# A change to a kernel

A Trainium2 kernel in Tile for eight cores. Each change is traced through the code before it is run; then its result is given, and at the end why.

## The inputs

From the reference program:

~~~python
D_MODEL = 1024
BATCH = 1
SEQ = 1024
DEPTH = 1
MIX_WIDTH = D_MODEL
CONV_WIDTH = MIX_WIDTH // 2
CONV_GROUPS = 8
CONV_K = 3
RET_WIDTH = MIX_WIDTH - CONV_WIDTH
RET_HEADS = 4
RET_HEAD_DIM = RET_WIDTH // RET_HEADS
RET_CHUNK = 128
ROPE_BASE = 10000.0
D_FF = 4 * D_MODEL
NORM_EPS = 1e-6
IN_COLS = 3 * CONV_WIDTH + 4 * RET_WIDTH
kernel_name = "hymba_conv_retention_hybrid"
_drawn_inputs = setup_float32
def setup_float32(seed: int = 0) -> dict:
    key = jax.random.key(0)
    ks = jax.random.split(key, 11)
    f32 = jnp.float32
    x = jax.random.normal(ks[0], (BATCH, SEQ, D_MODEL), f32)
    norm1_g = 1.0 + 0.05 * jax.random.normal(ks[1], (D_MODEL,), f32)
    w_in = jax.random.normal(ks[2], (D_MODEL, IN_COLS), f32) * D_MODEL ** -0.5
    conv_w = jax.random.normal(ks[3], (CONV_K, CONV_WIDTH), f32) * CONV_K ** -0.5
    conv_norm_g = 1.0 + 0.05 * jax.random.normal(ks[4], (CONV_WIDTH,), f32)
    ret_norm_g = 1.0 + 0.05 * jax.random.normal(ks[5], (RET_WIDTH,), f32)
    w_out = jax.random.normal(ks[6], (MIX_WIDTH, D_MODEL), f32) * MIX_WIDTH ** -0.5
    norm2_g = 1.0 + 0.05 * jax.random.normal(ks[7], (D_MODEL,), f32)
    w_up = jax.random.normal(ks[8], (D_MODEL, D_FF), f32) * D_MODEL ** -0.5
    w_down = jax.random.normal(ks[9], (D_FF, D_MODEL), f32) * D_FF ** -0.5
    final_norm_g = 1.0 + 0.05 * jax.random.normal(ks[10], (D_MODEL,), f32)
    return {"x": x, "norm1_g": norm1_g, "w_in": w_in, "conv_w": conv_w,
            "conv_norm_g": conv_norm_g, "ret_norm_g": ret_norm_g, "w_out": w_out,
            "norm2_g": norm2_g, "w_up": w_up, "w_down": w_down,
            "final_norm_g": final_norm_g}
def setup_float32(seed=0):
    import zlib
    import numpy as np
    out = dict(_drawn_inputs(seed))
    spreads = {}
    factors = {'ret_norm_g': 3.195, 'conv_norm_g': 2.812}
    for name, (base, spread) in spreads.items():
        noise = np.random.default_rng([zlib.crc32(name.encode()), seed]).standard_normal(out[name].shape)
        drawn = base * np.exp(spread * noise) if base else spread * noise
        out[name] = __import__('jax').numpy.asarray(drawn.astype(out[name].dtype))
    for name, factor in factors.items():
        out[name] = (out[name] * factor).astype(out[name].dtype)
    return out
def setup_inputs():
    return {k: jnp.asarray(v).astype(jnp.bfloat16) for k, v in setup_float32(0).items()}
~~~

## The kernel

This version passes the check below.

~~~python
import numpy as np
import ml_dtypes
from concourse import mybir, bass
from concourse.libnrt import PhysicalAddress, get_dma_mask_from_physical, logical_to_physical_core_id
from concourse.kernels.custom_comms.operand import DstId, remote_transfer
BF = mybir.dt.bfloat16
F32 = mybir.dt.float32
AF = mybir.ActivationFunctionType
ALU = mybir.AluOpType
ET = mybir.EngineType
EPS = 1e-6
def input_shard_spec():
    return {
        "x": (None, "hbm", None),
        "w_up": (None, "hbm"),
        "w_down": (None, "hbm"),
        "final_norm_g": ("hbm",),
    }
def _tables():
    bf = lambda a: np.ascontiguousarray(a.astype(np.float32)).astype(ml_dtypes.bfloat16)
    ident = np.eye(128)
    swap = np.zeros((128, 128))
    for j in range(128):
        swap[(j + 64) % 128, j] = 1.0
    ones = np.full((128, 128), 1.0 / 128)
    blk = np.kron(np.eye(2), np.full((64, 64), 1.0 / 64))
    cst = bf(np.concatenate([ident, swap, ones, blk], axis=1))
    inv = 1.0 / (10000.0 ** (np.arange(64) / 64.0))
    cs = np.zeros((2, 128, 1024))
    for half in range(2):
        ang = inv[:, None] * (np.arange(512) + 512 * half)[None, :]
        cs[half, :, :512] = np.concatenate([np.cos(ang)] * 2, axis=0)
        cs[half, :, 512:] = np.concatenate([-np.sin(ang), np.sin(ang)], axis=0)
    dec = np.zeros((4, 128, 640))
    zeta = np.zeros((4, 128, 5), np.float32)
    r = np.arange(512)
    for h in range(4):
        lg = np.log(1.0 - 2.0 ** (-5.0 - h))
        f = r[None, :128] - np.arange(128)[:, None]
        dec[h, :, :128] = np.where(f >= 0, np.exp(lg * np.maximum(f, 0)), 0.0) * 128 ** -0.5
        dec[h, :, 128:] = np.exp(lg * (r - 511.0))[None, :]
        zeta[h, :, :4] = (np.exp(lg * (511.0 - r)) * 128 ** -0.5).reshape(4, 128).T
        zeta[h, :, 4] = np.exp(lg * 512.0)
    return cst, bf(cs.reshape(256, 1024)), bf(dec.reshape(512, 640)), zeta.reshape(512, 5)
def _phys(lg, arm):
    return logical_to_physical_core_id(lg, arm.node_id_4, trn_type="TRN2")
def _engines(arm, targets):
    base = arm.logical % 128 - arm.logical % 8
    me = arm.pa.phys
    phs = [_phys(base + t, arm) for t in targets]
    legal = [get_dma_mask_from_physical(me, p) for p in phs]
    per = 16 // len(targets)
    order = sorted(range(len(targets)), key=lambda i: bin(legal[i]).count("1"))
    taken, masks = 0, [0] * len(targets)
    narrow = 0
    for l in legal:
        if bin(l).count("1") < 16:
            narrow |= l
    for i in order:
        free = legal[i] & ~taken
        pick = [e for e in range(16) if free >> e & 1 and not narrow >> e & 1]
        pick += [e for e in range(16) if free >> e & 1 and narrow >> e & 1]
        if bin(legal[i]).count("1") < 16:
            pick = [e for e in range(16) if free >> e & 1]
        pick = pick[:per]
        masks[i] = sum(1 << e for e in pick)
        taken |= masks[i]
    return [(PhysicalAddress.from_phys(p), m) for p, m in zip(phs, masks)]
def _spread_engines(arm):
    me = arm.logical % 8
    base = arm.logical % 128 - me
    phs = [_phys(base + t, arm) for t in range(8)]
    legal = [get_dma_mask_from_physical(arm.pa.phys, p) for p in phs]
    far = 0xffff
    for l in legal:
        far &= l
    split = lambda m: [sum(1 << e for e in es) for es in zip(*[iter([e for e in range(16) if m >> e & 1])] * 2)]
    groups = {True: split(0xffff & ~far), False: split(far)}
    if any(len(g) != 4 for g in groups.values()):
        return _engines(arm, list(range(8)))
    masks = [groups[l == 0xffff][(t ^ me) % 4] for t, l in enumerate(legal)]
    if any(masks[a] & masks[b] for a in range(8) for b in range(a)):
        return _engines(arm, list(range(8)))
    return [(PhysicalAddress.from_phys(p), m) for p, m in zip(phs, masks)]
def _gather_masks(arm):
    base = arm.logical % 128 - arm.logical % 8
    return [get_dma_mask_from_physical(_phys(base + t, arm), _phys(base, arm)) for t in range(8)]
def _xfer(pa, mask, sem, src, dst):
    return remote_transfer(dst_ids=[DstId(rid=pa.rid, pnc=pa.pnc)], dma_engine_mask=mask,
                           remote_sem=sem.sem, src=src, dst=dst)
def kernel(tc, ins, outs):
    nc = tc.nc
    out = outs[0][0]
    x = ins["x"][0]
    cst_np, cs_np, dec_np, zeta_np = _tables()
    cst_d = nc.inline_tensor(cst_np, name="cst_d")
    cs_d = nc.inline_tensor(cs_np, name="cs_d")
    dec_d = nc.inline_tensor(dec_np, name="dec_d")
    zeta_d = nc.inline_tensor(zeta_np, name="zeta_d")
    PE, ACT, DVE, POOL, SP = nc.tensor, nc.scalar, nc.vector, nc.gpsimd, nc.sync
    SYNC = mybir.DependencyInfo(mybir.DependencyClass.Sync, mybir.DependencyReason.DATA)
    with tc.sbuf_pool(name="sb", bufs=1) as sb, tc.psum_pool(name="ps", bufs=8) as ps:
        def bank(name, dt=F32, w=512):
            return ps.tile([128, w], dt, name=name, tag="b")
        flow = []
        def bulk(out_, in_, depth=3, after=()):
            d = SP.dma_start(out=out_, in_=in_)
            if len(flow) >= depth:
                tc.add_manual_dep(d.ins, flow[-depth].ins.name, SYNC, reason="pace")
            for a in after:
                tc.add_manual_dep(d.ins, a.ins.name, SYNC, reason="pace")
            flow.append(d)
            return d
        xq = [sb.tile([128, 2, 1024], BF, name=f"xq{i}", tag="big4", bufs=4) for i in range(2)]
        xt = [xq[t // 2][:, t % 2, :] for t in range(4)]
        cst = sb.tile([128, 512], BF, name="cst")
        g1v = sb.tile([8, 128], BF, name="g1v")
        ACT.dma_start(out=g1v[:], in_=ins["norm1_g"][:].rearrange("(k p) -> k p", p=128))
        for t, q in enumerate((SP, SP, ACT, SP)):
            q.dma_start(out=xt[t], in_=x[128 * t:128 * t + 128, :])
        nc.scalar.preload_act_table_set("natural_log_exp_and_others")
        ident, swap, ones, blk = (cst[:, 128 * i:128 * i + 128] for i in range(4))
        sin = sb.tile([128, 128], BF, name="sin")
        halo = sb.tile([128, 2], BF, name="halo")
        YR = sb.tile([128, 8, 128], BF, name="YR")
        YC = sb.tile([128, 8, 128], BF, name="YC")
        xr = [sb.tile([128, 512], BF, name=f"xr{s}") for s in range(2)]
        u2P = sb.tile([128, 4, 256], BF, name="u2P")
        ss2P = sb.tile([128, 2], F32, name="ss2P")
        hP = [sb.tile([128, 4, 256], BF, name=f"hP{g}") for g in range(4)]
        PIECES = ((0, 0, 512), (1, 0, 256), (1, 256, 128), (1, 384, 128))
        gat = [sb.tile([128, 8, 257], F32, name="gat0"), sb.tile([128, 8, 259], F32, name="gat1")]
        SPAN = ((0, 257), (0, 129), (129, 193), (193, 259))
        SUM = (0, 0, 257, 258)
        warm = sb.tile([128, 512], BF, name="warm")
        DVE.memset(warm[:], 0.0)
        DVE.memset(cst[:, 0:128], 1.0)
        POOL.affine_select(out=cst[:, 0:128], in_=cst[:, 0:128], pattern=[[-1, 128]], compare_op=ALU.is_equal,
                           fill=0.0, base=0, channel_multiplier=1)
        DVE.memset(sin[:], 0.0)
        DVE.memset(halo[:], 0.0)
        eps = sb.tile([128, 1], F32, name="eps")
        DVE.memset(eps[:], EPS)
        pid = SP.partition_id()
        half = SP.snap(pid % 2, min_val=0, max_val=1)
        head = SP.snap(pid // 2, min_val=0, max_val=3)
        hc = SP.snap(head * 128, min_val=0, max_val=384)
        win = ins["w_in"][:].rearrange("(k p) c -> p k c", p=128)
        wz = {}
        wpair = {}
        def load_w(nm, j):
            if nm in "kv":
                wpair["q" if nm == "k" else "g"] = w2 = sb.tile([128, 2, 8, 128], BF, name="wz_" + nm, tag="big4", bufs=4)
                wz[nm] = w2[:, 0]
            elif nm in wpair:
                wz[nm] = wpair[nm][:, 1]
            else:
                wz[nm] = sb.tile([128, 8, 128], BF, name="wz_" + nm)[:]
            bulk(wz[nm], win[:, :, bass.ds(hc + j * 512, 128)], depth=4)
        vec = sb.tile([9, 128], BF, name="vec")
        cs = sb.tile([128, 1024], BF, name="cs")
        dec = sb.tile([128, 640], BF, name="dec")
        zeta = sb.tile([128, 5], F32, name="zeta")
        load_w("k", 4)
        load_w("q", 3)
        load_w("v", 5)
        SP.dma_start(out=cst[:, 128:512], in_=cst_d[:, 128:512])
        bulk(cs[:], cs_d[bass.ds(half * 128, 128), :], depth=4)
        SP.dma_start(out=zeta[:], in_=zeta_d[bass.ds(hc, 128), :])
        load_w("g", 6)
        bulk(dec[:], dec_d[bass.ds(hc, 128), :], depth=4)
        SP.dma_start(out=vec[0:4, :], in_=ins["norm2_g"][:].rearrange("(k p) -> k p", p=128)[bass.ds(half * 4, 4), :])
        SP.dma_start(out=vec[4:7, :], in_=ins["conv_w"][:, bass.ds(hc, 128)])
        SP.dma_start(out=vec[7:8, :], in_=ins["conv_norm_g"][:].rearrange("(a c) -> a c", a=1)[:, bass.ds(hc, 128)])
        SP.dma_start(out=vec[8:9, :], in_=ins["ret_norm_g"][:].rearrange("(a c) -> a c", a=1)[:, bass.ds(hc, 128)])
        load_w("cc", 1)
        load_w("ch", 2)
        load_w("cb", 0)
        wo = sb.tile([128, 8, 512], BF, name="wo")
        wov = ins["w_out"][:].rearrange("(k p) c -> p k c", p=128)
        for kk in (4, 0):
            bulk(wo[:, kk:kk + 4, :], wov[:, kk:kk + 4, bass.ds(half * 512, 512)], depth=2)
        gf = sb.tile([128, 512], BF, name="gf")
        with tc.collective(
            replica_groups=[list(range(8))], sems=15,
            shared_outs=[t[:] for t in (sin, halo, YR, YC, *xr, u2P, ss2P, *hP, *gat)],
        ) as cc:
            s_state, s_halo, s_yr, s_yc, s_x, s_u, s_ss = cc.sems[0:7]
            s_h, s_gat = cc.sems[7:11], cc.sems[11:15]
            def pair_send(src, dst, sem, first_only=False):
                for arm in tc.SwitchCoreId([ET.Pool], n=256):
                    me = arm.logical % 8
                    if first_only and me % 2:
                        cc.wait_inc(sem, 16, acquire=[dst])
                        continue
                    (pa, mask), = _engines(arm, [me ^ 1])
                    cc.remote_dma_fused([_xfer(pa, mask, sem, src, dst)])
                if not first_only:
                    cc.wait_inc(sem, 16, acquire=[dst])
            def spread(src, dst, sem):
                for arm in tc.SwitchCoreId([ET.Pool], n=256):
                    me = arm.logical % 8
                    cc.remote_dma_fused([
                        _xfer(pa, mask, sem, src[:, 128 * (t // 2):128 * (t // 2) + 128], dst[:, me, :])
                        for t, (pa, mask) in enumerate(_spread_engines(arm))])
                cc.wait_inc(sem, 16, acquire=[dst[:]])
            def rms_rstd(dst, ss, n, power=-0.5):
                t = sb.tile(list(ss.shape), F32, name="lnt", tag="lnt", bufs=4)
                ACT.activation(t[:], ss, AF.Ln, bias=eps[:], scale=1.0 / n)
                ACT.activation(dst, t[:], AF.Exp, scale=power)
            xT = sb.tile([128, 8, 512], BF, name="xT", tag="big8", bufs=1)
            ss1 = sb.tile([128, 4], F32, name="ss1")
            rs = sb.tile([128, 4], F32, name="rs")
            def square(t, eng):
                junk = sb.tile([128, 1024], BF, name="junk", tag="t2", bufs=4)
                if eng is ACT:
                    ACT.activation(junk[:], xt[t], AF.Square, accum_out=ss1[:, t:t + 1])
                else:
                    DVE.tensor_tensor_reduce(junk[:], xt[t], xt[t], 1.0, 0.0, ALU.mult, ALU.add, accum_out=ss1[:, t:t + 1])
            def z_rows(z, nm, c0, w):
                for k in range(8):
                    PE.matmul(z, lhsT=wz[nm][:, k, :], rhs=xT[:, k, c0:c0 + w], start=(k == 0), stop=(k == 7))
            def z_tile(nm):
                z = bank("z" + nm)
                z_rows(z[:], nm, 0, 512)
                return z
            def halves(nm, between):
                z = bank("z" + nm)
                z_rows(z[:, 0:256], nm, 0, 256)
                between()
                z_rows(z[:, 256:512], nm, 256, 256)
                return z
            def zcopy(z, nm):
                zb = sb.tile([128, 512], BF, name="zb" + nm, tag="zb", bufs=2)
                ACT.copy(zb[:], z[:])
                return zb
            def swapped(zb, nm):
                sw = bank("sw" + nm)
                PE.matmul(sw[:], lhsT=swap, rhs=zb[:], start=True, stop=True)
                return sw
            def rotate(zb, sw, nm, eng):
                a = sb.tile([128, 512], BF, name="ra" + nm)
                b = sb.tile([128, 512], BF, name="rb" + nm)
                rot = sb.tile([128, 512], BF, name="rr" + nm)
                eng.tensor_tensor(a[:], zb[:], csr[:, 0:512], ALU.mult)
                DVE.tensor_tensor(b[:], sw[:], csr[:, 512:1024], ALU.mult)
                DVE.tensor_tensor(rot[:], a[:], b[:], ALU.add)
                return rot
            def group_sq(src, nm, c0, w):
                sq = sb.tile([128, w], BF, name="sq" + nm, tag="sqg", bufs=3)
                ACT.activation(sq[:], src[:, c0:c0 + w], AF.Square)
                return sq
            def group_rstd(dst, sq, mat, nm, c0, w):
                ms = bank("ms" + nm)
                PE.matmul(ms[:, 0:w], lhsT=mat, rhs=sq[:], start=True, stop=True)
                l = sb.tile([128, w], F32, name="l" + nm, tag="lg", bufs=2)
                ACT.activation(l[:], ms[:, 0:w], AF.Ln, bias=eps[:])
                ACT.activation(dst[:, c0:c0 + w], l[:], AF.Exp, scale=-0.5)
            f32t = lambda nm: sb.tile([128, 512], F32, name=nm, tag="f", bufs=5)
            bft = lambda nm: sb.tile([128, 512], BF, name=nm)
            with tc.manual_schedule(engines={ET.PE, ET.DVE, ET.Activation}):
                wp = bank("wp")
                for i in range(5):
                    PE.matmul(wp[:], lhsT=warm[:, 0:128], rhs=warm[:], start=True, stop=True)
                square(0, ACT)
                for t in range(4):
                    n = 5
                    tp, tq = bank("tp", BF, 1024), bank("tq", BF, 1024)
                    for k in range(8):
                        PE.transpose((tp if k < n else tq)[:, 128 * k:128 * k + 128], xt[t][:, 128 * k:128 * k + 128], ident)
                    if t == 0:
                        gp = bank("gp", BF, 1024)
                        PE.transpose(gp[:, 0:8], g1v[:], cst[0:8, 0:8])
                        g1T = sb.tile([128, 8], F32, name="g1T")
                        DVE.tensor_copy(g1T[:], gp[:, 0:8])
                    tv = tp[:].rearrange("p (k r) -> p k r", k=8)
                    c = slice(128 * t, 128 * t + 128)
                    DVE.tensor_tensor(xT[:, 0:n, c], tv[:, 0:n, :], g1T[:, 0:n].rearrange("p (k a) -> p k a", a=1).broadcast_to([128, n, 128]), ALU.mult)
                    for k in range(n, 8):
                        ACT.activation(xT[:, k, c], tq[:, 128 * k:128 * k + 128], AF.Copy, scale=g1T[:, k:k + 1])
                square(1, ACT)
                square(2, DVE)
                square(3, DVE)
                rms_rstd(rs[:], ss1[:], 1024)
                rh = sb.tile([128, 4], BF, name="rh")
                rl0 = sb.tile([128, 4], BF, name="rl0")
                DVE.tensor_copy(rh[:], rs[:])
                DVE.tensor_tensor(rl0[:], rs[:], rh[:], ALU.subtract)
                zk = halves("k", lambda: None)
                zbk = zcopy(zk, "k")
                rsb = sb.tile([128, 512], F32, name="rsb")
                zq = z_tile("q")
                rbp = bank("rbp")
                for t in range(4):
                    for i, p in enumerate((rh, rl0)):
                        PE.matmul(rbp[:, 128 * t:128 * t + 128], lhsT=p[:, t:t + 1].broadcast_to([128, 128]), rhs=ident, start=(i == 0), stop=(i == 1))
                ACT.copy(rsb[:], rbp[:])
                csr = sb.tile([128, 1024], BF, name="csr", tag="t2", bufs=4)
                DVE.tensor_tensor(csr[:].rearrange("p (j r) -> p j r", j=2), cs[:].rearrange("p (j r) -> p j r", j=2),
                                  rsb[:].rearrange("p (j r) -> p j r", j=1).broadcast_to([128, 2, 512]), ALU.mult)
                zbq = zcopy(zq, "q")
                zv = bank("zv")
                for t in range(4):
                    for k in range(8):
                        PE.matmul(zv[:, 128 * t:128 * t + 128], lhsT=xT[:, k, 128 * t:128 * t + 128], rhs=wz["v"][:, k, :],
                                  start=(k == 0), stop=(k == 7))
                    if t == 1:
                        swk = swapped(zbk, "k")
                kr = rotate(zbk, swk, "k", DVE)
                swq = swapped(zbq, "q")
                qr = rotate(zbq, swq, "q", POOL)
                rsb2 = sb.tile([128, 512], F32, name="rsb2")
                POOL.tensor_tensor(rsb2[:], rsb[:], rsb[:], ALU.mult)
                v = sb.tile([128, 4, 128], BF, name="v")
                for t in range(4):
                    ACT.activation(v[:, t, :], zv[:, 128 * t:128 * t + 128], AF.Copy, scale=rs[:, t:t + 1])
                vps = bank("vps", BF, 1024)
                PE.transpose(vps[:, 0:9], vec[:], cst[0:9, 0:9])
                vt = sb.tile([128, 9], F32, name="vt")
                DVE.tensor_copy(vt[:], vps[:, 0:9])
                taps = sb.tile([128, 3, 128], BF, name="taps")
                for j in range(3):
                    ACT.activation(taps[:, j, :], ident, AF.Copy, scale=vt[:, 4 + j:5 + j])
                kz = sb.tile([128, 4, 128], BF, name="kz")
                def key_rows():
                    kt = bank("kt", BF, 1024)
                    for t in range(4):
                        PE.transpose(kt[:, 128 * t:128 * t + 128], kr[:, 128 * t:128 * t + 128], ident)
                    DVE.tensor_tensor(kz[:], kt[:, 0:512].rearrange("p (t d) -> p t d", t=4),
                                      zeta[:, 0:4].rearrange("p (t a) -> p t a", a=1).broadcast_to([128, 4, 128]), ALU.mult)
                zg = halves("g", key_rows)
                zgs, ga, ge, gl, gd = f32t("zgs"), f32t("ga"), f32t("ge"), f32t("gl"), f32t("gd")
                DVE.tensor_tensor(zgs[:], zg[:], rsb[:], ALU.mult)
                st = bank("st")
                for i in (3, 0, 1, 2):
                    for t in range(i + 1):
                        PE.matmul(st[:, 128 * i:128 * i + 128], lhsT=kz[:, t, :], rhs=v[:, t, :], start=(t == 0), stop=(t == i))
                sout = sb.tile([128, 128], BF, name="sout")
                ACT.activation(sout[:], st[:, 384:512], AF.Copy, scale=zeta[:, 4:5])
                sc_in = sb.tile([128, 3, 128], BF, name="sc_in")
                ACT.copy(sc_in[:].rearrange("p t e -> p (t e)"), st[:, 0:384])
                sc = bank("sc")
                for i in range(4):
                    PE.matmul(sc[:, 128 * i:128 * i + 128], lhsT=kr[:, 128 * i:128 * i + 128], rhs=qr[:, 128 * i:128 * i + 128], start=True, stop=True)
                sm = sb.tile([128, 4, 128], BF, name="sm")
                DVE.tensor_tensor(sm[:], sc[:].rearrange("p (t r) -> p t r", t=4),
                                  dec[:, 0:128].rearrange("p (a r) -> p a r", a=1).broadcast_to([128, 4, 128]), ALU.mult)
                qy = bft("qy")
                POOL.tensor_tensor(qy[:], qr[:], dec[:, 128:640], ALU.mult)
                pair_send(sout[:], sin[:], s_state, first_only=True)
                for arm in tc.SwitchCoreId([ET.Pool], n=256):
                    me = arm.logical % 8
                    targets = [me, me ^ 1]
                    cc.remote_dma_fused([
                        _xfer(pa, mask, s_x, xt[me // 2][:, 512 * (t % 2):512 * (t % 2) + 512], xr[me % 2][:])
                        for t, (pa, mask) in zip(targets, _engines(arm, targets))])
                cc.wait_inc(s_x, 16, acquire=[xr[0][:], xr[1][:]])
                ACT.activation(ga[:], zgs[:], AF.Abs)
                ACT.activation(ge[:], ga[:], AF.Exp, scale=-1.0)
                ACT.activation(gl[:], ge[:], AF.Ln, bias=1.0)
                zcc = z_tile("cc")
                ccb = sb.tile([128, 512], F32, name="ccb")
                DVE.tensor_tensor(ccb[:], zcc[:], rsb2[:], ALU.mult)
                DVE.scalar_tensor_tensor(gd[:], zgs[:], 0.0, gl[:], ALU.min, ALU.subtract)
                o = bank("o")
                PE.matmul(o[:], lhsT=sin[:], rhs=qy[:], start=True, stop=False)
                for i in range(4):
                    c = slice(128 * i, 128 * i + 128)
                    if i:
                        PE.matmul(o[:, c], lhsT=sc_in[:, i - 1, :], rhs=qy[:, c], start=False, stop=False)
                    PE.matmul(o[:, c], lhsT=v[:, i, :], rhs=sm[:, i, :], start=False, stop=(i == 3))
                sqr = group_sq(o, "r", 0, 512)
                gs = bft("gs")
                ACT.activation(gs[:], gd[:], AF.Exp)
                sg = bft("sg")
                rr = bft("rr")
                zch = bank("zch")
                u = sb.tile([128, 512], BF, name="u")
                uh = sb.tile([128, 2], BF, name="uh")
                z_rows(zch[:, 256:512], "ch", 256, 256)
                group_rstd(rr, sqr, ones, "r", 0, 512)
                zch2 = bank("zch2")
                z_rows(zch2[:, 0:256], "ch", 0, 256)
                DVE.tensor_tensor(u[:, 256:512], zch[:, 256:512], ccb[:, 256:512], ALU.mult)
                DVE.tensor_copy(uh[:], u[:, 510:512])
                pair_send(uh[:], halo[:], s_halo, first_only=True)
                DVE.tensor_tensor(sg[:], zgs[:], gs[:], ALU.mult)
                DVE.tensor_tensor(u[:, 0:256], zch2[:, 0:256], ccb[:, 0:256], ALU.mult)
                yr0, yr = bft("yr0"), bft("yr")
                DVE.scalar_tensor_tensor(yr0[:], o[:], vt[:, 8:9], rr[:], ALU.mult, ALU.mult)
                yr_i = DVE.tensor_tensor(yr[:], yr0[:], sg[:], ALU.mult)
                spread(yr, YR, s_yr)
                CB = ((0, 256), (256, 256))
                zcb = [bank(f"zcb{i}") for i in range(2)]
                z_rows(zcb[0][:, 0:128], "cb", 0, 128)
                cv, cvh = bank("cv"), bank("cvh")
                for j in (2, 1, 0):
                    PE.matmul(cv[:, 2:512], lhsT=taps[:, j, :], rhs=u[:, j:j + 510], start=(j == 2), stop=(j == 0))
                PE.matmul(cvh[:, 0:2], lhsT=taps[:, 2, :], rhs=u[:, 0:2], start=True, stop=False)
                PE.matmul(cvh[:, 0:2], lhsT=taps[:, 0, :], rhs=halo[:], start=False, stop=False)
                PE.matmul(cvh[:, 0:1], lhsT=taps[:, 1, :], rhs=halo[:, 1:2], start=False, stop=False)
                PE.matmul(cvh[:, 1:2], lhsT=taps[:, 1, :], rhs=u[:, 0:1], start=False, stop=True)
                cr = sb.tile([128, 512], F32, name="cr")
                DVE.tensor_tensor(cr[:, 2:512], cv[:, 2:512], rsb[:, 2:512], ALU.mult)
                DVE.tensor_tensor(cr[:, 0:2], cvh[:, 0:2], rsb[:, 0:2], ALU.mult)
                z_rows(zcb[0][:, 128:256], "cb", 128, 128)
                z_rows(zcb[1][:, 0:256], "cb", 256, 256)
                po = [bank(f"po{i}") for i in range(4)]
                pc = lambda c: po[c][:, 0:256]
                def residual(c):
                    for q in range(2):
                        PE.matmul(pc(c)[:, 128 * q:128 * q + 128], lhsT=xr[q][:, 128 * c:128 * c + 128], rhs=ident, start=(q == 0), stop=False)
                def out_ret(c):
                    for h in range(4):
                        PE.matmul(pc(c), lhsT=wo[:, 4 + h, 128 * c:128 * c + 128], rhs=YR[:, 2 * h:2 * h + 2, :], start=False, stop=False)
                yc0, rc, yc = bft("yc0"), bft("rc"), bft("yc")
                for i, (c0, w) in enumerate(CB):
                    DVE.tensor_tensor(yc0[:, c0:c0 + w], zcb[i][:, 0:w], cr[:, c0:c0 + w], ALU.mult)
                    sq = sb.tile([128, w], BF, name=f"sqc{i}")
                    DVE.tensor_tensor(sq[:], yc0[:, c0:c0 + w], yc0[:, c0:c0 + w], ALU.mult)
                    group_rstd(rc, sq, blk, f"c{i}", c0, w)
                    if i == 0:
                        for c in range(4):
                            residual(c)
                for c0, w in CB:
                    yc_i = DVE.scalar_tensor_tensor(yc[:, c0:c0 + w], yc0[:, c0:c0 + w], vt[:, 7:8], rc[:, c0:c0 + w], ALU.mult, ALU.mult)
                spread(yc, YC, s_yc)
                for c in range(4):
                    out_ret(c)
                hb = sb.tile([128, 4, 256], BF, name="hb")
                u2 = sb.tile([128, 4, 256], BF, name="u2")
                for c in range(4):
                    for h in range(4):
                        PE.matmul(pc(c), lhsT=wo[:, h, 128 * c:128 * c + 128], rhs=YC[:, 2 * h:2 * h + 2, :], start=False, stop=(h == 3))
                    DVE.tensor_scalar(u2[:, c, :], pc(c), vt[:, c:c + 1], None, ALU.mult)
                    ACT.copy(hb[:, c, :], pc(c))
            wu = [sb.tile([128, 8, 512], BF, name=f"wu{g}", tag="big8" if g == 3 else f"wu{g}", bufs=1) for g in range(4)]
            wuv = ins["w_up"][:].rearrange("(k p) c -> p k c", p=128)
            wdv = ins["w_down"][:].rearrange("(f p) c -> p f c", p=128)
            wd = [sb.tile([128, 4, 512], BF, name=f"wd{i}", tag="big4" if i >= 4 else f"wd{i}", bufs=4 if i >= 4 else 1) for i in range(8)]
            def load_up(g, own, after=()):
                if own:
                    bulk(wu[g][:, 0:4, :], wuv[:, bass.ds(half * 4, 4), 512 * g:512 * g + 512], depth=2, after=after)
                else:
                    bulk(wu[g][:, 4:8, :], wuv[:, bass.ds(4 - half * 4, 4), 512 * g:512 * g + 512], depth=2, after=after)
            def load_down(i, after=()):
                off = half * 16 + 4 * i if i < 4 else 16 - half * 16 + 4 * (i - 4)
                bulk(wd[i][:], wdv[:, bass.ds(off, 4), :], depth=2, after=after)
            load_up(0, True)
            load_up(1, True)
            load_up(0, False, after=(yc_i,))
            load_up(1, False)
            load_up(2, True)
            load_up(2, False)
            load_up(3, True)
            load_up(3, False)
            for i in range(8):
                load_down(i)
            bulk(gf[:], ins["final_norm_g"][:].rearrange("(a c) -> a c", a=1).broadcast_to([128, 512]))
            pair_send(u2[:], u2P[:], s_u)
            hO = [sb.tile([128, 4, 256], BF, name=f"hO{g}", tag="t2", bufs=4) for g in range(4)]
            pu = {}
            def up(b, ks):
                if b not in pu:
                    pu[b] = bank("pu")
                for j in range(2):
                    f = 256 * (b % 2) + 128 * j
                    for k in ks:
                        PE.matmul(pu[b][:, 256 * j:256 * j + 256], lhsT=wu[b // 2][:, k, f:f + 128],
                                  rhs=(u2 if k < 4 else u2P)[:, k % 4, :], start=(k == 0 and j == 0), stop=(k == 7 and j == 1))
            def relu2(b):
                rl = sb.tile([128, 512], BF, name="rl", tag="rl", bufs=3)
                ACT.activation(rl[:], pu[b][:], AF.Relu)
                j = 2 * (b % 2)
                DVE.tensor_tensor(hO[b // 2][:, j:j + 2, :].rearrange("p j r -> p (j r)"), rl[:], rl[:], ALU.mult)
                if b % 2:
                    pair_send(hO[b // 2][:], hP[b // 2][:], s_h[b // 2])
            for b in range(4):
                up(b, range(4))
            hT = bank("hT", BF, 1024)
            for s in range(2):
                for c in range(4):
                    PE.transpose(hT[:, 512 * s + 128 * c:512 * s + 128 * c + 128], hb[:, c, 128 * s:128 * s + 128], ident)
            for b in range(4):
                up(b, range(4, 8))
                relu2(b)
            hres = sb.tile([128, 1024], BF, name="hres")
            DVE.tensor_copy(hres[:], hT[:])
            ss2 = sb.tile([128, 2], F32, name="ss2")
            for s in range(2):
                junk2 = sb.tile([128, 512], BF, name="junk2", tag="junk", bufs=2)
                ACT.activation(junk2[:], hres[:, 512 * s:512 * s + 512], AF.Square, accum_out=ss2[:, s:s + 1])
            pair_send(ss2[:], ss2P[:], s_ss)
            tot2 = sb.tile([128, 2], F32, name="tot2")
            DVE.tensor_tensor(tot2[:], ss2[:], ss2P[:], ALU.add)
            r2 = sb.tile([128, 2], F32, name="r2")
            rms_rstd(r2[:], tot2[:], 1024, power=-1.0)
            for b in range(4, 8):
                up(b, range(8))
                relu2(b)
            fin = [ET.Pool, ET.SP, ET.Activation, ET.DVE]
            def down(i):
                s, c0, w = PIECES[i]
                pd = bank("pd")
                for f in range(8):
                    src = hO[f] if f < 4 else hP[f - 4]
                    for j in range(4):
                        PE.matmul(pd[:, 0:w], lhsT=src[:, j, 128 * s:128 * s + 128], rhs=wd[f][:, j, c0:c0 + w],
                                  start=(f == 0 and j == 0), stop=(f == 7 and j == 3))
                hf = sb.tile([128, w], F32, name=f"hf{i}")
                DVE.scalar_tensor_tensor(hf[:], pd[:, 0:w], r2[:, s:s + 1], hres[:, 512 * s + c0:512 * s + c0 + w], ALU.mult, ALU.add)
                fo = gat[s][:, 0, :]
                a, b = SPAN[i]
                junk3 = sb.tile([128, 512], BF, name="junk3", tag="junk", bufs=2)
                ACT.activation(junk3[:, 0:w], hf[:], AF.Square, accum_out=fo[:, SUM[i]:SUM[i] + 1])
                DVE.tensor_tensor(fo[:, 1 + c0 // 2:1 + (c0 + w) // 2].bitcast(BF), hf[:], gf[:, c0:c0 + w], ALU.mult)
                for arm in tc.SwitchCoreId([ET.Pool], n=256):
                    me = arm.logical % 8
                    masks = _gather_masks(arm)
                    if me == 0:
                        cc.wait_inc(s_gat[i], sum(bin(m).count("1") for m in masks[1:]), acquire=[gat[s][:, 1:8, a:b]])
                        continue
                    pa = PhysicalAddress.from_phys(_phys(arm.logical % 128 - me, arm))
                    cc.remote_dma_fused([_xfer(pa, masks[me], s_gat[i], fo[:, a:b], gat[s][:, me, a:b])])
            def finish(s, ids):
                for arm in tc.SwitchCoreId(fin, n=256):
                    if arm.logical % 8:
                        continue
                    t4 = sb.tile([128, 4], F32, name="t4", tag="t4", bufs=2)
                    by_core = gat[s][:].rearrange("p (r m) a -> p r m a", m=2)
                    DVE.tensor_tensor(t4[:], by_core[:, :, 0, 0], by_core[:, :, 1, 0], ALU.add)
                    if len(ids) > 1:
                        t4b = sb.tile([128, 4], F32, name="t4b")
                        DVE.tensor_reduce(t4b[:], by_core[:, :, :, 257:259], mybir.AxisListType.XY, ALU.add)
                        DVE.tensor_tensor(t4[:], t4[:], t4b[:], ALU.add)
                    r4 = sb.tile([128, 4], F32, name="r4", tag="r4", bufs=2)
                    rms_rstd(r4[:], t4[:], 1024)
                    for p in range(4):
                        ft = sb.tile([128, 2, 512], BF, name="ft", tag="f", bufs=5)
                        for m in ((0, 1), (1, 2)) if p == 0 else ((0, 2),):
                            DVE.tensor_scalar(ft[:, m[0]:m[1], :], gat[s][:, 2 * p + m[0]:2 * p + m[1], 1:257].bitcast(BF),
                                              r4[:, p:p + 1], None, ALU.mult)
                            SP.dma_start(out=out[512 * s + 128 * p:512 * s + 128 * p + 128, 512 * m[0]:512 * m[1]].rearrange("r (m c) -> r m c", c=512),
                                         in_=ft[:, m[0]:m[1], :])
            down(0)
            down(1)
            finish(0, (0,))
            down(2)
            down(3)
            finish(1, (1, 2, 3))
~~~

## The check

Each version is built for the chip and then run in the instruction-level simulator with its race detector on. The run must end, and the outputs must be finite and agree with the reference within bounds. A version can fail by a data race, a semaphore race, a deadlock, NaN or inf, wrong values, a read of memory that it has not written, or a refusal by the build. The simulator fills memory that was never written with NaN and refuses most reads of bytes that still belong to an earlier tile. Tile gives a tile its slot at its first write; tiles of one tag take their slots in the order in which the code first writes them, while other ready work may be reordered; a deadlock over slots is found when the kernel is built.

## Change 1, to the kernel above

~~~diff
--- before.py
+++ after.py
@@ -41,7 +41,8 @@
         dec[h, :, 128:] = np.exp(lg * (r - 511.0))[None, :]
         zeta[h, :, :4] = (np.exp(lg * (511.0 - r)) * 128 ** -0.5).reshape(4, 128).T
         zeta[h, :, 4] = np.exp(lg * 512.0)
-    return cst, bf(cs.reshape(256, 1024)), bf(dec.reshape(512, 640)), zeta.reshape(512, 5)
+    every = np.kron(np.ones((4, 4)), np.eye(32)).astype(np.float32)
+    return cst, bf(cs.reshape(256, 1024)), bf(dec.reshape(512, 640)), zeta.reshape(512, 5), every
 def _phys(lg, arm):
     return logical_to_physical_core_id(lg, arm.node_id_4, trn_type="TRN2")
 def _engines(arm, targets):
@@ -85,6 +86,10 @@
 def _gather_masks(arm):
     base = arm.logical % 128 - arm.logical % 8
     return [get_dma_mask_from_physical(_phys(base + t, arm), _phys(base, arm)) for t in range(8)]
+def _gather_to_blocks(arm):
+    m = _gather_masks(arm)[arm.logical % 8]
+    es = [e for e in range(16) if m >> e & 1]
+    return [sum(1 << e for e in es[q::4]) for q in range(4)]
 def _xfer(pa, mask, sem, src, dst):
     return remote_transfer(dst_ids=[DstId(rid=pa.rid, pnc=pa.pnc)], dma_engine_mask=mask,
                            remote_sem=sem.sem, src=src, dst=dst)
@@ -92,11 +97,12 @@
     nc = tc.nc
     out = outs[0][0]
     x = ins["x"][0]
-    cst_np, cs_np, dec_np, zeta_np = _tables()
+    cst_np, cs_np, dec_np, zeta_np, every_np = _tables()
     cst_d = nc.inline_tensor(cst_np, name="cst_d")
     cs_d = nc.inline_tensor(cs_np, name="cs_d")
     dec_d = nc.inline_tensor(dec_np, name="dec_d")
     zeta_d = nc.inline_tensor(zeta_np, name="zeta_d")
+    every_d = nc.inline_tensor(every_np, name="every_d")
     PE, ACT, DVE, POOL, SP = nc.tensor, nc.scalar, nc.vector, nc.gpsimd, nc.sync
     SYNC = mybir.DependencyInfo(mybir.DependencyClass.Sync, mybir.DependencyReason.DATA)
     with tc.sbuf_pool(name="sb", bufs=1) as sb, tc.psum_pool(name="ps", bufs=8) as ps:
@@ -126,12 +132,10 @@
         YC = sb.tile([128, 8, 128], BF, name="YC")
         xr = [sb.tile([128, 512], BF, name=f"xr{s}") for s in range(2)]
         u2P = sb.tile([128, 4, 256], BF, name="u2P")
-        ss2P = sb.tile([128, 2], F32, name="ss2P")
+        ss2P = sb.tile([128, 5], F32, name="ss2P")
         hP = [sb.tile([128, 4, 256], BF, name=f"hP{g}") for g in range(4)]
-        PIECES = ((0, 0, 512), (1, 0, 256), (1, 256, 128), (1, 384, 128))
-        gat = [sb.tile([128, 8, 257], F32, name="gat0"), sb.tile([128, 8, 259], F32, name="gat1")]
-        SPAN = ((0, 257), (0, 129), (129, 193), (193, 259))
-        SUM = (0, 0, 257, 258)
+        gatA = sb.tile([128, 8, 257], F32, name="gatA")
+        gatB = [sb.tile([128, 8, 65], F32, name=f"gatB{t}") for t in range(4)]
         warm = sb.tile([128, 512], BF, name="warm")
         DVE.memset(warm[:], 0.0)
         DVE.memset(cst[:, 0:128], 1.0)
@@ -181,12 +185,14 @@
         for kk in (4, 0):
             bulk(wo[:, kk:kk + 4, :], wov[:, kk:kk + 4, bass.ds(half * 512, 512)], depth=2)
         gf = sb.tile([128, 512], BF, name="gf")
+        gfq = sb.tile([128, 128], BF, name="gfq")
+        every = sb.tile([128, 128], F32, name="every")
         with tc.collective(
-            replica_groups=[list(range(8))], sems=15,
-            shared_outs=[t[:] for t in (sin, halo, YR, YC, *xr, u2P, ss2P, *hP, *gat)],
+            replica_groups=[list(range(8))], sems=16,
+            shared_outs=[t[:] for t in (sin, halo, YR, YC, *xr, u2P, ss2P, *hP, gatA, *gatB)],
         ) as cc:
             s_state, s_halo, s_yr, s_yc, s_x, s_u, s_ss = cc.sems[0:7]
-            s_h, s_gat = cc.sems[7:11], cc.sems[11:15]
+            s_h, s_gat = cc.sems[7:11], cc.sems[11:16]
             def pair_send(src, dst, sem, first_only=False):
                 for arm in tc.SwitchCoreId([ET.Pool], n=256):
                     me = arm.logical % 8
@@ -457,6 +463,9 @@
             for i in range(8):
                 load_down(i)
             bulk(gf[:], ins["final_norm_g"][:].rearrange("(a c) -> a c", a=1).broadcast_to([128, 512]))
+            for q in range(4):
+                SP.dma_start(out=gfq[32 * q:32 * q + 32, :], in_=ins["final_norm_g"][128 * q:128 * q + 128].rearrange("(a c) -> a c", a=1).broadcast_to([32, 128]))
+            SP.dma_start(out=every[:], in_=every_d[:, :])
             pair_send(u2[:], u2P[:], s_u)
             hO = [sb.tile([128, 4, 256], BF, name=f"hO{g}", tag="t2", bufs=4) for g in range(4)]
             pu = {}
@@ -477,74 +486,107 @@
                     pair_send(hO[b // 2][:], hP[b // 2][:], s_h[b // 2])
             for b in range(4):
                 up(b, range(4))
-            hT = bank("hT", BF, 1024)
-            for s in range(2):
-                for c in range(4):
-                    PE.transpose(hT[:, 512 * s + 128 * c:512 * s + 128 * c + 128], hb[:, c, 128 * s:128 * s + 128], ident)
+            hT, hq = bank("hT", BF, 1024), bank("hq")
+            for c in range(4):
+                PE.transpose(hT[:, 128 * c:128 * c + 128], hb[:, c, 0:128], ident)
+            for t in range(4):
+                for q in range(4):
+                    PE.matmul(hq[32 * q:32 * q + 32, 128 * t:128 * t + 128], lhsT=hb[:, q, 128 + 32 * t:160 + 32 * t], rhs=ident,
+                              start=True, stop=True, tile_position=(0, 32 * q))
             for b in range(4):
                 up(b, range(4, 8))
                 relu2(b)
             hres = sb.tile([128, 1024], BF, name="hres")
-            DVE.tensor_copy(hres[:], hT[:])
-            ss2 = sb.tile([128, 2], F32, name="ss2")
+            DVE.tensor_copy(hres[:, 0:512], hT[:, 0:512])
+            DVE.tensor_copy(hres[:, 512:1024], hq[:])
+            ss2 = sb.tile([128, 5], F32, name="ss2")
             for s in range(2):
                 junk2 = sb.tile([128, 512], BF, name="junk2", tag="junk", bufs=2)
-                ACT.activation(junk2[:], hres[:, 512 * s:512 * s + 512], AF.Square, accum_out=ss2[:, s:s + 1])
+                if s == 0:
+                    ACT.activation(junk2[:], hres[:, 0:512], AF.Square, accum_out=ss2[:, 0:1])
+                for t in range(4 * s):
+                    ACT.activation(junk2[:, 128 * t:128 * t + 128], hres[:, 512 + 128 * t:640 + 128 * t], AF.Square, accum_out=ss2[:, 1 + t:2 + t])
             pair_send(ss2[:], ss2P[:], s_ss)
-            tot2 = sb.tile([128, 2], F32, name="tot2")
+            tot2 = sb.tile([128, 5], F32, name="tot2")
             DVE.tensor_tensor(tot2[:], ss2[:], ss2P[:], ALU.add)
-            r2 = sb.tile([128, 2], F32, name="r2")
-            rms_rstd(r2[:], tot2[:], 1024, power=-1.0)
+            r2 = sb.tile([128, 5], F32, name="r2")
+            rms_rstd(r2[:, 0:1], tot2[:, 0:1], 1024, power=-1.0)
             for b in range(4, 8):
                 up(b, range(8))
                 relu2(b)
             fin = [ET.Pool, ET.SP, ET.Activation, ET.DVE]
-            def down(i):
-                s, c0, w = PIECES[i]
+            hs = [*hO, *hP]
+            def rows(pd, fo, w, r2s, h, g):
+                hf = sb.tile([128, w], F32, name="hf", tag=f"hf{w}", bufs=2)
+                DVE.scalar_tensor_tensor(hf[:], pd, r2s, h, ALU.mult, ALU.add)
+                junk3 = sb.tile([128, 512], BF, name="junk3", tag="junk", bufs=2)
+                ACT.activation(junk3[:, 0:w], hf[:], AF.Square, accum_out=fo[:, 0:1])
+                DVE.tensor_tensor(fo[:, 1:1 + w // 2].bitcast(BF), hf[:], g, ALU.mult)
+            def down_first():
                 pd = bank("pd")
                 for f in range(8):
-                    src = hO[f] if f < 4 else hP[f - 4]
                     for j in range(4):
-                        PE.matmul(pd[:, 0:w], lhsT=src[:, j, 128 * s:128 * s + 128], rhs=wd[f][:, j, c0:c0 + w],
-                                  start=(f == 0 and j == 0), stop=(f == 7 and j == 3))
-                hf = sb.tile([128, w], F32, name=f"hf{i}")
-                DVE.scalar_tensor_tensor(hf[:], pd[:, 0:w], r2[:, s:s + 1], hres[:, 512 * s + c0:512 * s + c0 + w], ALU.mult, ALU.add)
-                fo = gat[s][:, 0, :]
-                a, b = SPAN[i]
-                junk3 = sb.tile([128, 512], BF, name="junk3", tag="junk", bufs=2)
-                ACT.activation(junk3[:, 0:w], hf[:], AF.Square, accum_out=fo[:, SUM[i]:SUM[i] + 1])
-                DVE.tensor_tensor(fo[:, 1 + c0 // 2:1 + (c0 + w) // 2].bitcast(BF), hf[:], gf[:, c0:c0 + w], ALU.mult)
+                        PE.matmul(pd[:], lhsT=hs[f][:, j, 0:128], rhs=wd[f][:, j, :], start=(f == 0 and j == 0), stop=(f == 7 and j == 3))
+                fo = gatA[:, 0, :]
+                rows(pd[:], fo, 512, r2[:, 0:1], hres[:, 0:512], gf[:])
                 for arm in tc.SwitchCoreId([ET.Pool], n=256):
                     me = arm.logical % 8
                     masks = _gather_masks(arm)
                     if me == 0:
-                        cc.wait_inc(s_gat[i], sum(bin(m).count("1") for m in masks[1:]), acquire=[gat[s][:, 1:8, a:b]])
+                        cc.wait_inc(s_gat[4], sum(bin(m).count("1") for m in masks[1:]), acquire=[gatA[:, 1:8, :]])
                         continue
                     pa = PhysicalAddress.from_phys(_phys(arm.logical % 128 - me, arm))
-                    cc.remote_dma_fused([_xfer(pa, masks[me], s_gat[i], fo[:, a:b], gat[s][:, me, a:b])])
-            def finish(s, ids):
+                    cc.remote_dma_fused([_xfer(pa, masks[me], s_gat[4], fo, gatA[:, me, :])])
+            def down(t):
+                pd = bank("pd")
+                for f in range(8):
+                    for j in range(4):
+                        for q in range(4):
+                            PE.matmul(pd[32 * q:32 * q + 32, 0:128], lhsT=hs[f][:, j, 128 + 32 * t:160 + 32 * t], rhs=wd[f][:, j, 128 * q:128 * q + 128],
+                                      start=(f == 0 and j == 0), stop=(f == 7 and j == 3), tile_position=(0, 32 * q))
+                fo = sb.tile([128, 65], F32, name=f"fo{t}")
+                rows(pd[:, 0:128], fo, 128, r2[:, 1 + t:2 + t], hres[:, 512 + 128 * t:640 + 128 * t], gfq[:])
+                for arm in tc.SwitchCoreId([ET.Pool], n=256):
+                    me = arm.logical % 8
+                    pa = PhysicalAddress.from_phys(_phys(arm.logical % 128 - me, arm))
+                    part = slice(32 * (me // 2), 32 * (me // 2) + 32)
+                    cc.remote_dma_fused([
+                        _xfer(pa, m, s_gat[t], fo[32 * q:32 * q + 32, :], gatB[t][part, 4 * (me % 2) + q, :])
+                        for q, m in enumerate(_gather_to_blocks(arm))])
+                    if me == 0:
+                        cc.wait_inc(s_gat[t], sum(bin(m).count("1") for m in _gather_masks(arm)), acquire=[gatB[t][:]])
+            def finish_first():
                 for arm in tc.SwitchCoreId(fin, n=256):
                     if arm.logical % 8:
                         continue
-                    t4 = sb.tile([128, 4], F32, name="t4", tag="t4", bufs=2)
-                    by_core = gat[s][:].rearrange("p (r m) a -> p r m a", m=2)
+                    t4 = sb.tile([128, 4], F32, name="t4")
+                    by_core = gatA[:].rearrange("p (r m) a -> p r m a", m=2)
                     DVE.tensor_tensor(t4[:], by_core[:, :, 0, 0], by_core[:, :, 1, 0], ALU.add)
-                    if len(ids) > 1:
-                        t4b = sb.tile([128, 4], F32, name="t4b")
-                        DVE.tensor_reduce(t4b[:], by_core[:, :, :, 257:259], mybir.AxisListType.XY, ALU.add)
-                        DVE.tensor_tensor(t4[:], t4[:], t4b[:], ALU.add)
-                    r4 = sb.tile([128, 4], F32, name="r4", tag="r4", bufs=2)
+                    r4 = sb.tile([128, 4], F32, name="r4")
                     rms_rstd(r4[:], t4[:], 1024)
                     for p in range(4):
                         ft = sb.tile([128, 2, 512], BF, name="ft", tag="f", bufs=5)
-                        for m in ((0, 1), (1, 2)) if p == 0 else ((0, 2),):
-                            DVE.tensor_scalar(ft[:, m[0]:m[1], :], gat[s][:, 2 * p + m[0]:2 * p + m[1], 1:257].bitcast(BF),
-                                              r4[:, p:p + 1], None, ALU.mult)
-                            SP.dma_start(out=out[512 * s + 128 * p:512 * s + 128 * p + 128, 512 * m[0]:512 * m[1]].rearrange("r (m c) -> r m c", c=512),
-                                         in_=ft[:, m[0]:m[1], :])
+                        DVE.tensor_scalar(ft[:], gatA[:, 2 * p:2 * p + 2, 1:257].bitcast(BF), r4[:, p:p + 1], None, ALU.mult)
+                        SP.dma_start(out=out[128 * p:128 * p + 128, :].rearrange("r (m c) -> r m c", c=512), in_=ft[:])
+            def finish(t):
+                for arm in tc.SwitchCoreId(fin, n=256):
+                    if arm.logical % 8:
+                        continue
+                    t1 = sb.tile([128, 1], F32, name=f"t1_{t}")
+                    DVE.tensor_reduce(t1[:], gatB[t][:, :, 0], mybir.AxisListType.X, ALU.add)
+                    r1 = sb.tile([128, 1], F32, name=f"r1_{t}")
+                    rms_rstd(r1[:], t1[:], 1024)
+                    ft = sb.tile([128, 8, 128], BF, name="ft", tag="f", bufs=5)
+                    DVE.tensor_scalar(ft[:], gatB[t][:, :, 1:65].bitcast(BF), r1[:], None, ALU.mult)
+                    SP.dma_start(out=out[512:1024, :].rearrange("(p t i) c -> t p i c", p=4, t=4)[t],
+                                 in_=ft[:].rearrange("(p i) s c -> p i (s c)", p=4))
+            tm = bank("tm")
+            PE.matmul(tm[:, 0:4], lhsT=every[:], rhs=tot2[:, 1:5], start=True, stop=True)
+            rms_rstd(r2[:, 1:5], tm[:, 0:4], 1024, power=-1.0)
+            down_first()
             down(0)
-            down(1)
-            finish(0, (0,))
-            down(2)
-            down(3)
-            finish(1, (1, 2, 3))
+            finish_first()
+            for t in range(1, 4):
+                down(t)
+                finish(t - 1)
+            finish(3)
~~~

### Trace

1. The diff, hunk by hunk.
 - `_tables` adds `every`, a 128x128 float32 `kron(ones(4,4), eye(32))`, with `every_d`.
 - `_gather_to_blocks` cuts a core's mask to core 0 into four by `es[q::4]`.
 - `ss2P` grows to 5 columns. `gat` becomes `gatA` [128,8,257] and four `gatB` [128,8,65].
 - `gfq` and `every` are new in SBUF and are loaded on SP. The collective takes 16 semaphores, and `s_gat` has five.
 - `hT` keeps the first 128 rows. A new bank `hq` takes the others by 16 matmuls with `tile_position=(0, 32*q)`.
 - `ss2`, `tot2` and `r2` have 5 columns; bank `tm` sums across partitions.
 - `down` is split into `down_first` and four `down(t)`; `finish` is split likewise, with tags `hf512`, `hf128`, `fo{t}`, `t1_{t}` and `r1_{t}`.

2. Layout of `hq`. For t=0, q=0, `hb[:, 0, 128:160]` is K=128, M=32; against `ident` it gives rows 0..31 of the second half and columns 0..127, at partitions 0..31. For t=2, q=1 it gives rows 64..95 and columns 128..255, at partitions 32..63. For t=3, q=3 it gives rows 96..127 and columns 384..511, at partitions 96..127. All 128 partitions and 512 columns are written before `DVE.tensor_copy(hres[:, 512:1024], hq[:])`. `hT[:, 0:512]` is likewise covered by c=0..3.

3. Does a later `start=True` in `hq` damage an earlier block? In the Trainium skill's PSUM page, `first_mm` clears bits over bank x quadrant and leaves data. Each block is one matmul with no later accumulation, so nothing is lost. The output start partition 32q matches the column tile.

4. Accumulation in `down(t)`. The order is f, j, q; at f=0, j=0 four starts hit quadrants 0, 1, 2, 3. Would the start for q=1 clear q=0? The zero region covers only the written quadrant, so the four groups are independent. At f=3, j=2 all four add. At f=7, j=3 all stop. The tiles share row position 0, so the warning about different row tiles in one bank does not apply. Every partition of `pd[:, 0:128]` is written.

5. Squares. For s=0 `range(0)` is empty and column 0 is written. For s=1, t runs 0..3 and writes columns 1..4. So `ss2` is full before `pair_send(ss2[:], ss2P[:], s_ss)`. `tot2` holds, at partition 32q+i and column 1+t, both cores' share for column block q of row 32t+i.

6. `tm`: output m sums the partitions with p%32 = m%32, which are the four blocks of the same row. That is the full 1024-column sum, repeated in each quadrant, as `rms_rstd(r2[:, 1:5], ...)` needs. Both operands are float32 in SBUF and the output is float32 PSUM; a matmul takes fp32 by loading its own weights. ACT may read PSUM. `r2[:, 0:1]` is written earlier, and all five columns exist before `down(0)`.

7. Bank order: `pu` x4, `hT`, `hq`, `pu` x4, `tm`, `pd`. Six banks are live before `relu2(0)`; `pu` 4 and 5 take the seventh and eighth, and `pu` 6 reuses a bank freed by `relu2`. Does `tm` block `pd` in a cycle? `tm` needs `tot2` and `every`, neither of which depends on a `pd`. No cycle appears.

8. `down_first`: `rows` writes index 0 and 1..256 of `gatA[:, 0, :]`. Cores 1..7 send all 257 words to slot `me`; core 0 waits for the bit sum of `masks[1:]` and acquires slots 1..7. `finish_first` adds the two halves of each row pair. Complete.

9. `down(t)` sends. `fo[32q:32q+32, :]` goes to `gatB[t][part, 4*(me%2)+q, :]`. Core 0 fills partitions 0..31, slots 0..3; core 3 fills 32..63, slots 4..7; core 7 fills 96..127, slots 4..7. The 32 blocks are disjoint and cover the tile. Each engine posts one increment; the four submasks add up to the mask, so the eight senders post the sum over `_gather_masks(arm)`, core 0 included. A mask of 16 gives four engines per block and one of 8 gives two. Core 0 sends before it waits, and no other core waits here. Each `s_gat` is used once; five are named by `cc.sems[11:16]`.

10. Is `gfq` right? Partitions 32q..32q+31 receive gain columns 128q..128q+127, the block held there. The local gain vector has 512 entries, as the `gf` load shows. Both loads precede their readers.

11. Reduction in `finish(t)`: eight partial sums at index 0 give the full row sum. `gatB[t][:, :, 1:65].bitcast(BF)` is [128,8,128], matching `ft`. At partition 32p+i, slot 4m+q lands at column 512m+128q, so `s c` is column order.

12. The output DMA. `out[512:1024,:].rearrange("(p t i) c -> t p i c", p=4, t=4)[t]` is row 512+128p+32t+i, which is correct. The SBUF side is `ft[:].rearrange("(p i) s c -> p i (s c)", p=4)`: steps 32 rows x4, one row x32, then 1024 elements. The Trainium skill's DMA page warns that the partition is taken from dim 0 and that a later dim stepping whole partitions mis-addresses. Does that apply? Left as written, i=1 would read 2048 bytes further in the same partition, in the next "f" slot. However, 32 rows x4 followed by one row x32 is exactly one row x128, so the first two dims fold into one partition dim, unlike the page's `(k p) f -> p k f`, which cannot fold. The printed lines do not show whether the fold is made before descriptors are formed. This suspicion stays open.

13. Space, in bytes per partition. `gat` was 8*257*4 + 8*259*4 = 16512; now 8224 + 4*2080 = 16544. `hf` goes from 4096 to 5120; `gfq` 256, `every` 512 and four `fo` 1040 are added. The growth is about 2.9 KB. A total over the printed tiles comes near 196.6 KB against about 212,800 bytes usable, so it fits.

14. Slots in the loops. `ft` is 2048 bytes in each finish, as tag "f" holds; eight are used over five slots, each released by its store. `hf128` has two slots for four users. `junk` still has two. `lnt` takes [128,1] to [128,5]-class tiles and its readers finish at once.

15. Weighing. Layouts, sums, semaphore counts and banks agree. The riskiest access is the store of step 12: its dims fold to the 128 partitions of `ft` in order, and its DRAM side names each row once. If the fold is not made, the store reads other tiles' bytes or is refused. Because the folded form is the same linear walk, a pass is forecast, with clear doubt on that one line.

Verdict before the run: it passes the check (chance of passing: 60 in 100).

### Result

The version read memory that it had not written, or went out of bounds.

~~~text
concourse.bass_interp.WorkerFailure: Worker process crashed during simulation: 1 (exit code 1)
Worker 1 raised ValueError: ft_5399: access pattern [[32768, 4], [1, 32768]] at element offset 0, with 2-byte elements, spans bytes [0, 65536) of each partition, counted from the tensor's first byte there, but the tensor's bytes there are [0, 2048). On trn2 a run past the end does not wrap into the next partition: it lands on whatever is allocated after the tensor in the same one. Keep the access inside the tensor, or allocate one tensor that covers the whole range
~~~

## Trying a fix

Step 12 found this: `ft_5399` in `finish(t)` is walked as `[[32768, 4], [1, 32768]]`. The 32 rows merged into the run, so it spans 65536 bytes where the tile has 2048. A repair must keep all partitions in dim 0; one store per quadrant does.

~~~diff
--- before.py
+++ after.py
@@ -579,6 +579,7 @@
                     ft = sb.tile([128, 8, 128], BF, name="ft", tag="f", bufs=5)
                     DVE.tensor_scalar(ft[:], gatB[t][:, :, 1:65].bitcast(BF), r1[:], None, ALU.mult)
-                    SP.dma_start(out=out[512:1024, :].rearrange("(p t i) c -> t p i c", p=4, t=4)[t],
-                                 in_=ft[:].rearrange("(p i) s c -> p i (s c)", p=4))
+                    for p in range(4):
+                        r0 = 512 + 128 * p + 32 * t
+                        SP.dma_start(out=out[r0:r0 + 32, :], in_=ft[32 * p:32 * p + 32, :, :].rearrange("i s c -> i (s c)"))
             tm = bank("tm")
             PE.matmul(tm[:, 0:4], lhsT=every[:], rhs=tot2[:, 1:5], start=True, stop=True)
~~~

Each store now takes 32 partitions in dim 0 and 1024 contiguous elements, exactly the 2048 bytes of `ft`. The sixteen stores cover rows 512 to 1023 once, and no space or semaphore count of the collective changes. The slot of `ft` is released only after four stores. What remains is a second fault that the stop hid, in the split sends or the values; the trace's counts and layouts argue against one. Chance of passing: 87 in 100.

The patched version passed the check.

The run confirms that the four stores keep every access inside `ft` and that the outputs agree with the reference within bounds; the patched version was not run on a chip. The patch cures the fault. It gives up the single store per `finish(t)`: four stores now read each `ft`, and its slot waits for all of them. The layout of the change is kept whole.

## Why change 1 failed

Only dim 0 of an SBUF-side pattern selects partitions; later dims step inside the partition. The Trainium skill's DMA page gives this as measured on trn2: such a pattern builds, runs and reads unrelated SBUF bytes, so on trn2 the stored rows would be wrong, likely without an error (not run). Before the change, `in_=ft[:, m[0]:m[1], :]` left all 128 partitions in dim 0.

The trace in hindsight. Step 12 found the line and the rule, then left it: "32 rows x4 followed by one row x32 is exactly one row x128, so the first two dims fold into one partition dim". That fold was assumed. The printed rearrange asks for `p i (s c)`, with dim 0 of size 4, and the rule goes by dim 0 alone. The row step equals the row length, so the dims that do merge are `i` and `(s c)`; this arithmetic was available. The page's warning is about any later dim that steps whole partitions, and `i` is one, as `k` is in `(k p) f -> p k f`; the contrast that step 12 drew between the two does not hold.

Step 15 then called the line a doubt and forecast a pass, though the rule condemned it as written.

Step 14's "[128,1] to [128,5]-class tiles" is inexact: the `rms_rstd` inputs have 1 or 4 columns. It does not bear on the fault.

To carry over. When a DMA's SBUF side is rearranged so that the partition axis is split into two dims, count only dim 0 as partitions and compare the later dims' span with the tile's bytes per partition; do not assume the split dims fold back.
